# A change to a kernel

A Trainium2 kernel in raw Bass. Each change is traced through the code before it is run; then its result is given, and at the end why.

## The inputs

From the reference program:

~~~python
D_MODEL = 1024
BATCH = 1
SEQ = 512
DEPTH = 2
GRID_W = 64
CTX_LEN = 256
EPS = 1e-6
ROPE_BASE = 10000.0
NEG_INF = -1e30
D_MIX = D_MODEL
GROUP_W = D_MIX // 4
MLA_HEADS = 4
MLA_NOPE = 64
MLA_ROPE = 32
MLA_V = GROUP_W // MLA_HEADS
MLA_Q_RANK = D_MODEL // 4
MLA_KV_RANK = D_MODEL // 8
Q_BLOCK = 128
FN_W = GROUP_W
FN_GROUPS = 4
NA_HEADS = 4
NA_HD = GROUP_W // NA_HEADS
NA_WIN_H = 8
NA_WIN_W = 16
NA_QCOL = 16
NA_KCOL = NA_QCOL + NA_WIN_W
CV_W = GROUP_W
CV_K = 31
D_FF = 4 * D_MODEL
IN_WIDTHS = (MLA_Q_RANK, MLA_KV_RANK, MLA_ROPE, GROUP_W, GROUP_W, GROUP_W, FN_W, 2 * CV_W)
D_IN = MLA_Q_RANK + MLA_KV_RANK + MLA_ROPE + 3 * GROUP_W + FN_W + 2 * CV_W
kernel_name = "hybrid_mla_fnet_natten_conformer_dit"
_drawn_inputs = setup_inputs
def setup_inputs(seed: int = 0) -> dict:
    key = jax.random.key(seed)
    ks = iter(jax.random.split(key, 32))
    def nrm(shape, scale):
        return jax.random.normal(next(ks), shape, jnp.float32) * scale
    def gain(shape):
        return 1.0 + nrm(shape, 0.05)
    L = DEPTH
    return {
        "x": nrm((BATCH, SEQ, D_MODEL), 1.0),
        "c": nrm((BATCH, D_MODEL), 1.0),
        "ctx": nrm((BATCH, CTX_LEN, D_MODEL), 1.0),
        "c_ctx": nrm((D_MODEL,), 1.0),
        "w_mod": nrm((L, D_MODEL, 6 * D_MODEL), 0.5 * D_MODEL ** -0.5),
        "b_mod": nrm((L, 6 * D_MODEL), 0.01),
        "norm1_g": gain((L, D_MODEL)),
        "norm2_g": gain((L, D_MODEL)),
        "w_in": nrm((L, D_MODEL, D_IN), D_MODEL ** -0.5),
        "mla_q_norm": gain((L, MLA_Q_RANK)),
        "mla_w_uq": nrm((L, MLA_Q_RANK, MLA_HEADS * (MLA_NOPE + MLA_ROPE)), MLA_Q_RANK ** -0.5),
        "mla_kv_norm": gain((L, MLA_KV_RANK)),
        "mla_w_ukv": nrm((L, MLA_KV_RANK, MLA_HEADS * (MLA_NOPE + MLA_V)), MLA_KV_RANK ** -0.5),
        "na_rpb": nrm((L, NA_HEADS, 2 * NA_WIN_H - 1, 2 * NA_WIN_W - 1), 0.5),
        "cv_w_dw": nrm((L, CV_K, CV_W), CV_K ** -0.5),
        "cv_b_dw": nrm((L, CV_W), 0.01),
        "cv_ln_g": gain((L, CV_W)),
        "cv_ln_b": nrm((L, CV_W), 0.01),
        "w_out": nrm((L, D_MIX, D_MODEL), D_MIX ** -0.5),
        "w_ff1": nrm((L, D_MODEL, D_FF), D_MODEL ** -0.5),
        "w_ff2": nrm((L, D_FF, D_MODEL), D_FF ** -0.5),
        "final_g": gain((D_MODEL,)),
    }
def setup_inputs(seed=0):
    import zlib
    import numpy as np
    out = dict(_drawn_inputs(seed))
    spreads = {}
    factors = {'ctx': 3.145,
     'b_mod': 2.688,
     'norm1_g': 5.208,
     'mla_q_norm': 8.0,
     'mla_w_uq': 2.798,
     'mla_kv_norm': 8.0,
     'na_rpb': 7.895,
     'cv_b_dw': 8.0,
     'cv_ln_g': 7.353,
     'cv_ln_b': 8.0}
    for name, (base, spread) in spreads.items():
        noise = np.random.default_rng([zlib.crc32(name.encode()), seed]).standard_normal(out[name].shape)
        drawn = base * np.exp(spread * noise) if base else spread * noise
        out[name] = __import__('jax').numpy.asarray(drawn.astype(out[name].dtype))
    for name, factor in factors.items():
        out[name] = (out[name] * factor).astype(out[name].dtype)
    return out
~~~

## The kernel

This version passes the check below. Parts that the changes do not touch are left out, as marked.

~~~python
from contextlib import ExitStack
import concourse.bass as bass
from concourse import mybir
F32 = mybir.dt.float32
F32R = mybir.dt.float32r
ACT = mybir.ActivationFunctionType
ALU = mybir.AluOpType
AX_X = mybir.AxisListType.X
P = 128
D = 1024
KT = D // P
LAT, CTX = 512, 256
T = LAT + CTX
LAYERS = 2
ROWS, COLS = 8, 64
HEADS = 4
HD = 64
FFC = 4
TAPS, HALO = 31, 15
# ... lines 20 to 24 left out
NA_SCALE = HD ** -0.5
WINDOW0 = [0, 64, 192, 256]
VARIANT = [0, 1, 1, 2]
PB, PG1, PG2, PQN, PKVN, PCW, PCB, PLG, PLB = 0, 48, 56, 64, 66, 67, 129, 131, 133
# ... lines 29 to 40 left out
MOD0, MPARTS = 4, 4
def panel_order():
    order = [("in", 0, i) for i in range(16)]
    order += [("modp", 0, c, s) for c in range(MOD0, 12) for s in range(MPARTS)]
    order += [("out", 0, i) for i in range(8)]
    m1 = [("modd", 1, c, s) for c in range(12) for s in range(MPARTS)]
# ... lines 47 to 64 left out
RAWS = 4
# ... lines 66 to 73 left out
def trunk(nc, x, panels, mods, par, w_uq, w_ukv, bias, rope, dft, dft_ch, out):
    ctx = ExitStack()
    with ctx:
# ... lines 77 to 82 left out
        def new(name, shape, dt=F32, size=None):
            n = 4
            for s in shape[1:]:
                n *= s
            o = top[0]
            top[0] += ((size or n) + 31) // 32 * 32
            return at(name, shape, dt, o)
        ROW = T * 4
        X = new("X", [P, KT, T])
        HHI = new("HHI", [P, KT, T], F32R)
        HLO = new("HLO", [P, KT, T], F32R)
        CHI = new("CHI", [P, KT, T], F32R)
        CLO = new("CLO", [P, KT, T], F32R)
        RAW = new("RAW", [P, RAWS, 1024])
        WLO = at("WLO", [P, RAWS, 1024], F32R, places["RAW"])
        WHI = new("WHI", [P, RAWS, 1024], F32R)
        YPAD = new("YPAD", [P, 2, PADW])
        NAQ = new("NAQ", [P, 2, T])
        NAK = new("NAK", [P, 2, T])
        CACC = new("CACC", [P, 2, CONVW])
        BM = new("BM", [P, 3, HEADS, 256])
        CS = new("CS", [P, T])
        CSD = new("CSD", [P, 256])
        IDENT = new("IDENT", [P, P])
        ONES = new("ONES", [P, P])
        PAR = new("PAR", [P, NPAR])
        MODT = new("MODT", [P, LAYERS, 48, 2])
        AC = new("AC", [P, LAYERS, 2, KT, 2])
# ... lines 111 to 116 stand in the diff
        assert base + top[0] <= nc.sbuf_usable_end, (base + top[0], nc.sbuf_usable_end)
        MPRO = [at(f"MPRO{c}", [P, MPARTS, 1024], F32, o) for c, o in enumerate(
            [places["CHI"], places["CHI"] + 16384, places["CHI"] + 32768, places["HHI"]])]
        ACCP = at("ACCP", [P, MOD0, 3, 512], F32, places["HLO"])
        h0 = places["HHI"]
        QT = at("QT", [P, HEADS, T], F32, h0)
        KTT = at("KTT", [P, HEADS, T], F32, h0 + 4 * ROW)
        VM = at("VM", [P, 6, 256], F32, h0 + 8 * ROW)
# ... lines 125 to 128 left out
        QA = at("QA", [P, 2, T], F32, l0)
        WUQ = at("WUQ", [P, 2, 512], F32, l0 + 2 * ROW)
        WUKV = at("WUKV", [P, 512], F32, l0 + 2 * ROW + 4096)
        NAVT = at("NAVT", [P, 2, T], F32, l0 + 4 * ROW)
        SIG = at("SIG", [P, T], F32, l0 + 6 * ROW)
        PTN = at("PTN", [P, 3, 4, P], F32, places["YPAD"])
# ... lines 135 to 139 left out
        FU = at("FU", [P, 2, T], F32, c0 + 4 * ROW)
        KRT = at("KRT", [P, T], F32, c0 + 6 * ROW)
        ROT = at("ROT", [P, T], F32, c0 + 7 * ROW)
        SQC = at("SQC", [P, 2, T], F32, l0 + 6 * ROW)
        RSTD = at("RSTD", [P, T], F32, places["YPAD"])
        PTC = at("PTC", [P, 2, 2, CTX], F32, places["YPAD"])
        XN = at("XN", [P, 2, T], F32, places["NAQ"])
# ... lines 147 to 150 left out
        PTM = [at("PTM0", [P, 6, LAT], F32, places["NAQ"]), at("PTM1", [P, 6, LAT], F32, places["BM"])]
        CTMP = at("CTMP", [P, T], F32, places["CS"])
        OUTT = at("OUTT", [P, 2, LAT], F32, places["NAK"])
        PS = ctx.enter_context(nc.psum_tensor("PS", [P, 8 * 512], F32))
# ... lines 155 to 161 stand in the diff
        hi_done, lo_done, w_used = sem("hi_done"), sem("lo_done"), sem("w_used")
        job_done, pads_ready = sem("job_done"), sem("pads_ready")
        g_free = [sem("g_free0"), sem("g_free1")]
# ... lines 165 to 172 stand in the diff
            ("sq_ready", "sq_used", "ln_done", "rstd_ready", "xn_ready", "hhi_ready",
             "hlo_ready"))
        L2 = range(LAYERS)
        def per_layer(*names):
            return ([sem(f"{n}_l{k}") for k in L2] for n in names)
        (bias_in, rope_in, wu_in, in_evac, glu_done, conv_step, kv_stat, kv_ln, kv_rstd, q_stat, q_ln,
         q_rstd, kvn_ready, qn_ready, kr_part, kr_ready, q_nope, q_part, kt_ready,
         dft_used, cat_hi, cat_lo) = per_layer(
            "bias_in", "rope_in", "wu_in", "in_evac", "glu_done", "conv_step", "kv_stat", "kv_ln",
            "kv_rstd", "q_stat", "q_ln", "q_rstd", "kvn_ready", "qn_ready", "kr_part", "kr_ready", "q_nope",
            "q_part", "kt_ready", "dft_used", "cat_hi", "cat_lo")
        dft_in = [[sem(f"dft_in{s}_l{k}") for s in range(2)] for k in L2]
        (mean_done, cen_done, csq_done, var_done, cln_done, crstd_done, cn_done) = per_layer(
            "mean_done", "cen_done", "csq_done", "var_done", "cln_done", "crstd_done", "cn_done")
        def per_att(n):
            return [[sem(f"{n}_{a}_l{k}") for a in ("na", "mla")] for k in L2]
        (s_ready, s_bias, nm_ready, exp_done, ri_ready, pn_ready, t_ready, pt_ready, pt_used) = (
            per_att(n) for n in ("s_ready", "s_bias", "nm_ready", "exp_done", "ri_ready", "pn_ready", "t_ready",
                                 "pt_ready", "pt_used"))
        hid_hi, hid_lo = per_layer("hid_hi", "hid_lo")
        out_ready, out_sent = sem("out_ready"), [sem("out_sent0"), sem("out_sent1")]
        def pcol(l, c, n=1):
            return PAR[:, l * PL + c:l * PL + c + n]
# ... lines 196 to 213 left out
        def units(l, a):
# ... lines 215 to 218 left out
            return [u for h in range(HEADS) for u in
# ... lines 220 to 222 left out
        S_RING, T_RING, P_RING = [3, 2], [2, 1], 3
        def s_at(a, u, n):
            return PS[:, (512, 1024)[a] * (u % S_RING[a]):][:, 0:n]
        def t_at(a, u, n):
            return bank[3 + u % 2][:, 0:n] if a == 0 else PS[:, 2048:2048 + n]
        def av_at(a, c):
            return bank[(5, 6)[a] + c]
# ... lines 230 to 233 left out
        def split_ahead(l, idx, last_chunk):
            turns = FFC - 1 if last_chunk else 0
# ... lines 236 to 243 left out
        def _(sp):
            def load(i, p, n):
                sp.dma_start(RAW[:, i, :], panels[p, :, :]).then_inc(raw_in[i], 16)
            def place_free(p, j=0, pe=0, dv=0):
                if ORDER[p] == "modd":
                    sp.wait_ge(mod_step, j * (4 * dv) + 4 * (ON_DVE[p] + 1))
# ... lines 250 to 257 left out
            for c in range(MOD0):
                sp.dma_start(MPRO[c][:], mods[MPARTS * c:MPARTS * (c + 1)].rearrange("s p m -> p s m")).then_inc(
# ... lines 260 to 290 left out
        def _(act):
# ... lines 292 to 294 left out
            def mod_copy(c):
                if c == MOD0:
                    act.wait_ge(row_zero, 1)
                act.wait_ge(w_used, P_MOD + MPARTS * (c - MOD0 + 1))
                act.activation(MODROW[0:2, :], MODACC[0:2, :], ACT.Copy).then_inc(mod_row, 1)
# ... lines 300 to 311 left out
            def modulate(k, l, n, w):
                act.wait_ge(ac_ready, 2 * l + n + 1)
                for kt in range(KT):
# ... lines 315 to 317 left out
                    for v, (a, b) in enumerate(spans(w)):
                        sh = MODT[:, l, (SH1, SH2)[n] + kt, v:v + 1]
                        ac = AC[:, l, n, kt, v:v + 1]
                        act.activation(HT[:, kt % 2, a:b], XN[:, kt % 2, a:b], ACT.Identity, bias=sh, scale=ac)
                        last = act.activation(HHI[:, kt, a:b], XN[:, kt % 2, a:b], ACT.Identity, bias=sh, scale=ac)
                    last.then_inc(hhi_ready, 1)
            def cat_tile(l, f, pieces):
# ... lines 325 to 327 left out
                for a, b, src, func, kw, perm in pieces:
                    for dst in (CTMP[:, a:b], CHI[:, c, a:b]):
                        if perm:
                            dst = dst.rearrange("p (c r) -> p c r", r=ROWS)
                        last = act.activation(dst, src, func, **kw)
                last.then_inc(cat_hi[l], 1)
            def attention(l, a):
                us = units(l, a)
                f = (4, 6)[a]
                def probs(u):
                    h, q, c = us[u]
                    n = CTX if c else (LAT, T)[a]
# ... lines 340 to 345 left out
                def turned(u):
                    h, q, c = us[u]
                    act.wait_ge(t_ready[l][a], u + 1)
                    if a == 0:
                        n = CTX if c else LAT
                        if u >= P_RING:
                            act.wait_ge(pt_used[l][a], u - P_RING + 1)
                        dst = PTN[:, u % P_RING, 0:n // P, :]
                        src = t_at(a, u, n).rearrange("p (t q) -> p t q", q=P)
# ... lines 355 to 361 stand in the diff
                    act.activation(dst, src, ACT.Copy).then_inc(pt_ready[l][a], 1)
                def finish(hh):
                    act.wait_ge(pt_used[l][a], (hh + 1) * (len(us) // 2 if a == 0 else 4 if l == 0 else 2))
                    pieces = [(0, LAT, av_at(a, 0), ACT.Copy, {}, False)]
                    if l == 0:
                        pieces.append((LAT, T, av_at(a, 1)[:, 0:CTX], ACT.Copy, {}, False))
                    cat_tile(l, f + hh, pieces)
                lag = 2
# ... lines 370 to 381 stand in the diff
            def conv_squares(l):
                w = T if l == 0 else LAT
                for ct in range(2):
                    act.wait_ge(cen_done[l], ct + 1)
                    for a, b in spans(w):
                        s = 0 if a == 0 else CTX0 - LAT
                        last = act.activation(SQC[:, ct, a:b], CACC[:, ct, a + s:b + s], ACT.Square)
                    last.then_inc(csq_done[l], 1)
# ... lines 390 to 392 left out
                act.activation(RSTDC[:, 0:w], STAT[:, 0:w], ACT.Ln, bias=EPSC, scale=1.0 / 256).then_inc(cln_done[l], 1)
                act.wait_ge(cln_done[l], 1)
                act.activation(RSTDC[:, 0:w], RSTDC[:, 0:w], ACT.Exp, scale=-0.5).then_inc(crstd_done[l], 1)
# ... lines 396 to 402 stand in the diff
                        pieces.append((LAT, T, CACC[:, ct, CTX0:CTX0 + CTX], ACT.Silu, kw, False))
                    cat_tile(l, ct, pieces)
            act.wait_ge(par_in, 16)
# ... lines 406 to 411 left out
            for l in L2:
# ... lines 413 to 419 left out
                for i in range(16):
# ... lines 421 to 425 left out
                    src = G[n % 2][:, 0:wt]
                    if tile == "kr":
                        continue
# ... lines 429 to 431 left out
                    if tile[0] == "a":
                        act.activation(CACC[:, ct, 0:wt], src, ACT.Copy).then_inc(free, 1)
                    elif tile[0] == "g":
                        if ct:
                            act.wait_ge(glu_done[l], 1)
                        act.activation(SIG[:, 0:wt], src, ACT.Sigmoid).then_inc(free, 1)
                    elif tile == "kv":
                        act.activation(KVA[:, 0:wt], src, ACT.Copy)
                        act.activation(RKV[:, 0:wt], src, ACT.Square).then_inc(free, 1)
                    elif tile[0] == "q":
                        act.activation(QA[:, ct, 0:wt], src, ACT.Copy)
                        act.activation(SQQ[:, ct, 0:wt], src, ACT.Square).then_inc(free, 1)
                    else:
                        dst, sc = {"f": (FU, 1.0), "nq": (NAQ, NA_SCALE), "nk": (NAK, 1.0), "nv": (NAVT, 1.0)}[tile[:-1]]
                        act.activation(dst[:, ct, 0:wt], src, ACT.Copy, scale=sc).then_inc(free, 1)
# ... lines 447 to 460 left out
                for h in range(HEADS):
                    last = act.activation(KTT[64:96, h, :], KRT[64:96, :], ACT.Copy)
                last.then_inc(kt_ready[l], 1)
                for i, job in enumerate(JOBS[l]):
                    n = G_JOB[l] + i
                    if job[:2] == "ab":
                        continue
# ... lines 468 to 472 left out
                    elif job[0] == "q":
                        act.activation(QT[0:64, j, 0:w], G[n % 2][0:64, 0:w], ACT.Copy).then_inc(q_nope[l], 1)
                    else:
                        V = VM if job[:2] == "vm" else VN
# ... lines 477 to 479 left out
                        conv_squares(l)
                    if job == "q0":
                        conv_rstd(l)
# ... lines 483 to 490 stand in the diff
                    act.dma_start(DFT[:, s % 2, :], dft[s]).then_inc(dft_in[l][s % 2], 16)
                if l == 0:
                    mod_copy(7)
                for ct in range(2):
                    n = G_DFT[l] + ct
                    act.wait_ge(job_done, JD[l] + len(JOBS[l]) + ct + 1)
                    pieces = [(0, LAT, G[n % 2][:, 0:LAT], ACT.Copy, dict(scale=(LAT * HD) ** -0.5), False)]
                    if l == 0:
                        pieces.append((LAT, T, G[n % 2][:, LAT:T], ACT.Copy, dict(scale=(CTX * HD) ** -0.5), False))
# ... lines 500 to 513 left out
                def chunk(l, j, last_chunk):
                    w = T if l == 0 else LAT
                    steps = FF_STEPS[l]
                    for idx, (kind, i) in enumerate(steps):
                        q = P_FF[l] + idx + AHEAD
                        nxt = split_ahead(l, idx, last_chunk)
# ... lines 520 to 523 left out
                        if kind == "m":
                            continue
# ... lines 526 to 535 left out
                        elif last_chunk and i > KT:
                            square(2 * l + 2, i - KT - 1, w, n - 1 + 16 * (FFC - 1))
                    if last_chunk:
# ... lines 539 to 544 left out
        def _(pe):
            def three(dst, wk, k_slot, hi, lo, kt, w, start, stop):
                wcol = slice(wk * P, (wk + 1) * P)
                for wt, xt, first, last in ((WHI, hi, True, False), (WHI, lo, False, False), (WLO, hi, False, True)):
                    for a, b in spans(w):
                        mm = pe.matmul(dst[:, a:b], wt[:, k_slot, wcol], xt[:, kt, a:b], start=start and first,
                                       stop=stop and last)
                return mm
# ... lines 553 to 563 stand in the diff
                mod_total(c, ACC, [[0], [1]])
            def mod_panel(m):
                p, s = P_MOD + m, m % MPARTS
                pe.wait_ge(raw_in[p % RAWS], 16 * (p // RAWS + 1))
                if s == 0:
                    pe.wait_ge(mod_done, MOD0 + m // MPARTS)
                for kk in range(2):
                    mm = pe.matmul(MODACC[0:2, :], CSILU[:, 2 * s + kk, :], RAW[:, p % RAWS, 512 * kk:512 * (kk + 1)],
                                   start=(s == 0 and kk == 0), stop=(s == MPARTS - 1 and kk == 1))
                mm.then_inc(w_used, 1)
            def mod_turn(c):
                pe.wait_ge(mod_row, c - MOD0 + 1)
                for i in range(4):
                    mm = pe.transpose(MODTP[:, i * P:(i + 1) * P], MODROW[:, i * P:(i + 1) * P], IDENT[:])
                mm.then_inc(mod_col, 1)
            def stat(k, kt, w):
                pe.wait_ge(sq_ready, KT * k + kt + 1)
                for a, b in spans(w):
                    mm = pe.matmul(STAT[:, a:b], ONES[:], SQ[:, kt % 2, a:b], start=(kt == 0), stop=(kt == KT - 1))
# ... lines 583 to 589 stand in the diff
                        pe.wait_ge(exp_done[l][a], u - S_RING[a] + 1)
                    q0 = (LAT if c else 0) + q * P
                    if a == 0:
                        hp = slice(HD * (h % 2), HD * (h % 2) + HD)
                        lhs = NAQ[hp, h // 2, q0:q0 + P]
                        keys = [(0, LAT, T)] if c else [(0, WINDOW0[q], WINDOW0[q] + 256), (256, LAT, T)]
                        src = [(o, NAK[hp, h // 2, x0:x1]) for o, x0, x1 in keys]
                    else:
                        lhs = QT[0:96, h, q0:q0 + P]
                        keys = [(0, LAT, T)] if c else [(0, 0, LAT), (LAT, LAT, T)]
                        src = [(o, KTT[0:96, h, x0:x1]) for o, x0, x1 in keys]
                    S = s_at(a, u, 768 if a else 512)
                    for o, k in src:
                        mm = pe.matmul(S[:, o:o + k.shape[-1]], lhs, k, start=True, stop=True)
                    mm.then_inc(s_ready[l][a], 1)
                def turn(u):
                    h, q, c = us[u]
                    n = (CTX if c else (LAT, T)[a]) // P
                    pe.wait_ge(pn_ready[l][a], u + 1)
                    if u >= T_RING[a]:
                        pe.wait_ge(pt_ready[l][a], u - T_RING[a] + 1)
                    tp = t_at(a, u, n * P)
                    for t in range(n):
                        mm = pe.transpose(tp[:, t * P:(t + 1) * P], PEXP[:, u % P_RING, t * P:(t + 1) * P], IDENT[:])
                    mm.then_inc(t_ready[l][a], 1)
                def values(u):
                    h, q, c = us[u]
                    pe.wait_ge(pt_ready[l][0], u + 1)
                    if u >= per:
                        pe.wait_ge(cat_hi[l], 5)
                    if c:
                        tiles = [4, 5]
                    else:
                        tiles = {0: [0, 1], 1: [6, 7], 2: [7, 8], 3: [2, 3]}[q] + [4, 5]
                    dst = av_at(0, int(c))[HD * (h % 2):HD * (h % 2) + HD, q * P:(q + 1) * P]
                    for t, vt in enumerate(tiles):
# ... lines 626 to 654 stand in the diff
                        if s % 6 == 5:
                            mod_turn(8 + s // 6)
            def conv_mean(l):
                w = T if l == 0 else LAT
                pe.wait_ge(conv_step[l], 2 * TAPS)
                for ct in range(2):
                    for a, b in spans(w):
                        s = 0 if a == 0 else CTX0 - LAT
                        mm = pe.matmul(STAT[:, a:b], ONES[:], CACC[:, ct, a + s:b + s], start=(ct == 0), stop=(ct == 1))
                mm.then_inc(mean_done[l], 1)
            def conv_variance(l):
                w = T if l == 0 else LAT
                pe.wait_ge(cen_done[l], 2)
                for ct in range(2):
                    pe.wait_ge(csq_done[l], ct + 1)
                    for a, b in spans(w):
                        mm = pe.matmul(STAT[:, a:b], ONES[:], SQC[:, ct, a:b], start=(ct == 0), stop=(ct == 1))
# ... lines 672 to 676 left out
            for c in range(MOD0):
                pe.wait_ge(mpro_dve, (c + 1) * (KT + len(V1_DVE)))
                pe.wait_ge(mpro_pool, (c + 1) * (2 * len(V1_POOL) - 1))
                mod_total(c, ACCP[:, c], [[0], [1, 2]])
            for l in L2:
                w = T if l == 0 else LAT
                k = 2 * l
                for i in range(16):
# ... lines 685 to 695 left out
                    if TILES[i] == "q1":
                        pe.wait_ge(*in_sq(l, "kv"))
                        for a, b in spans(T):
                            mm = pe.matmul(STAT[:, a:b], ONES[:], RKV[:, a:b], start=True, stop=True)
                        mm.then_inc(kv_stat[l], 1)
                    if TILES[i] == "f1":
                        pe.wait_ge(*in_sq(l, "q1"))
                        pe.wait_ge(kv_ln[l], 1)
                        for ct in range(2):
                            for a, b in spans(w):
                                mm = pe.matmul(STAT[:, a:b], ONES[:], SQQ[:, ct, a:b], start=(ct == 0), stop=(ct == 1))
# ... lines 707 to 710 left out
                for i, job in enumerate(JOBS[l]):
# ... lines 712 to 714 left out
                    dst = G[n % 2]
                    if job[:2] == "kn":
                        for a, b in spans(T):
                            mm = pe.matmul(dst[0:64, a:b], WUKV[:, 64 * j:64 * j + 64], KVA[:, a:b], start=True, stop=True)
                    elif job[:2] == "vm":
                        for t in range(3):
                            mm = pe.matmul(dst[:, 256 * t:256 * t + 256], KVA[:, (3 * j + t) * P:(3 * j + t + 1) * P],
                                           WUKV[:, 256:512], start=True, stop=True)
                    elif job[0] == "q":
                        if j == 0:
                            pe.wait_ge(qn_ready[l], 1)
                        for ct in range(2):
                            for a, b in spans(w):
                                mm = pe.matmul(dst[:, a:b], WUQ[:, ct, P * j:P * j + P], QA[:, ct, a:b], start=(ct == 0),
                                               stop=(ct == 1))
                    elif job[:2] == "vn":
                        for t in range(3):
                            vt = 3 * j + t
# ... lines 733 to 777 left out
                pe.wait_ge(cat_hi[l], 4)
                attention(l, 0)
                if l == 0:
                    pe.wait_ge(mod_done, 12)
                attention(l, 1)
                k = 2 * l + 1
                for m in range(KT):
# ... lines 785 to 787 left out
                    for f, kt in enumerate(CAT_ORDER):
# ... lines 789 to 796 left out
                def chunk(l, j, last_chunk):
                    w = T if l == 0 else LAT
                    steps = FF_STEPS[l]
                    for idx, (kind, i) in enumerate(steps):
                        p = P_FF[l] + idx
                        if kind == "m":
                            continue
# ... lines 804 to 818 left out
                        if last_chunk and i >= KT + 2:
                            stat(2 * l + 2, i - KT - 2, w)
                    if last_chunk:
# ... lines 822 to 826 left out
        @block.vector
        def _(dve):
            def split_lo(i, p):
# ... lines 830 to 843 stand in the diff
                        n = 2 * kk + v
                        src = RAW[:, p % RAWS, 512 * kk:512 * (kk + 1)]
# ... lines 846 to 852 stand in the diff
                            dve.scalar_tensor_tensor(ACC[:, v, :], src, cs, ACC[:, v, :], ALU.mult,
                                                     ALU.add).then_inc(mod_step, 1)
            def coef(l, n):
                for v in range(2):
                    last = dve.scalar_tensor_tensor(AC[:, l, n, :, v], MODT[:, l, (SC1, SC2)[n]:(SC1, SC2)[n] + KT, v], 1.0,
                                                    pcol(l, (PG1, PG2)[n], KT), ALU.add, ALU.mult)
                last.then_inc(ac_ready, 1)
            def normalize(k, w):
                dve.wait_ge(rstd_ready, k + 1)
                for kt in range(KT + 1):
                    if kt < KT:
                        if kt >= 2:
                            dve.wait_ge(hhi_ready, KT * k + kt - 1)
                        dve.tensor_tensor(XN[:, kt % 2, 0:w], X[:, kt, 0:w], RSTD[:, 0:w], ALU.mult).then_inc(
# ... lines 867 to 872 left out
            def cat_low(l, f):
                w = T if l == 0 else LAT
                c = CAT_ORDER[f]
                dve.wait_ge(cat_hi[l], f + 1)
                dve.tensor_tensor(CLO[:, c, 0:w], CTMP[:, 0:w], CHI[:, c, 0:w].bitcast(F32), ALU.subtract).then_inc(
                    cat_lo[l], 1)
            def residual(l, m, n, gate, w):
                for v, (a, b) in enumerate(spans(w)):
                    last = dve.scalar_tensor_tensor(X[:, m, a:b], G[n % 2][:, a:b], MODT[:, l, gate + m, v:v + 1],
                                                    X[:, m, a:b], ALU.mult, ALU.add)
                last.then_inc(g_free[n % 2], 1)
            def attention(l, a):
                us = units(l, a)
                per = len(us) // 2
                def maxima(u):
                    h, q, c = us[u]
                    n = CTX if c else (LAT, T)[a]
                    dve.wait_ge(s_ready[l][a], u + 1)
                    S = s_at(a, u, n)
                    if a == 0 and not c:
                        dve.tensor_tensor(S[:, 0:256], S[:, 0:256], BM[:, VARIANT[q], h, :], ALU.add).then_inc(
                            s_bias[l][0], 1)
                        dve.wait_ge(s_bias[l][0], len([1 for x in us[:u + 1] if not x[2]]))
                    if a == 0:
                        dve.tensor_reduce(NMX[:, a, u:u + 1], S, AX_X, ALU.max, negate=True).then_inc(nm_ready[l][a], 1)
                    else:
                        dve.tensor_reduce(RIN[:, a, u:u + 1], S, AX_X, ALU.max, negate=True).then_inc(s_bias[l][1], 1)
                        dve.wait_ge(s_bias[l][1], u + 1)
                        dve.tensor_scalar(NMX[:, a, u:u + 1], RIN[:, a, u:u + 1], MLA_SCALE, None, ALU.mult).then_inc(
                            nm_ready[l][a], 1)
                def norm(u):
                    h, q, c = us[u]
                    n = CTX if c else (LAT, T)[a]
                    dve.wait_ge(exp_done[l][a], u + 1)
                    dve.reciprocal(RIN[:, a, u:u + 1], SUM[:, a, u:u + 1]).then_inc(ri_ready[l][a], 1)
                    dve.wait_ge(ri_ready[l][a], u + 1)
                    pr = PEXP[:, u % P_RING, 0:n]
# ... lines 910 to 924 stand in the diff
                dve.wait_ge(*in_sq(l, f"a{ct}"))
                dve.wait_ge(*in_sq(l, f"g{ct}"))
                y = YPAD[:, ct, HALO:HALO + LAT].rearrange("p (r c) -> p c r", r=ROWS)
                last = dve.tensor_tensor(y, CACC[:, ct, 0:LAT].rearrange("p (c r) -> p c r", r=ROWS),
                                         SIG[:, 0:LAT].rearrange("p (c r) -> p c r", r=ROWS), ALU.mult)
                if l == 0:
                    last = dve.tensor_tensor(YPAD[:, ct, CTX0 + HALO:CTX0 + HALO + CTX], CACC[:, ct, LAT:T],
                                             SIG[:, LAT:T], ALU.mult)
                last.then_inc(glu_done[l], 1)
            def conv_tap(l, at):
                ct, tap = CONV_ORDER[at]
                wide = CONVW if l == 0 else LAT
                acc, y = CACC[:, ct, 0:wide], YPAD[:, ct, tap:tap + wide]
                if tap == 0:
                    dve.wait_ge(glu_done[l], ct + 1)
                    dve.tensor_scalar(acc, y, pcol(l, PCW + ct), pcol(l, PCB + ct), ALU.mult, ALU.add).then_inc(
                        conv_step[l], 1)
                else:
                    dve.wait_ge(conv_step[l], CONV_ORDER.index((ct, tap - 1)) + 1)
                    dve.scalar_tensor_tensor(acc, y, pcol(l, PCW + 2 * tap + ct), acc, ALU.mult, ALU.add).then_inc(
                        conv_step[l], 1)
            def conv_center(l):
                w = T if l == 0 else LAT
                dve.wait_ge(mean_done[l], 1)
                for ct in range(2):
                    for a, b in spans(w):
                        s = 0 if a == 0 else CTX0 - LAT
                        y = CACC[:, ct, a + s:b + s]
                        last = dve.scalar_tensor_tensor(y, STAT[:, a:b], -1.0 / 256, y, ALU.mult, ALU.add)
                    last.then_inc(cen_done[l], 1)
            def conv_low(l):
                w = T if l == 0 else LAT
                dve.wait_ge(crstd_done[l], 1)
                for ct in range(2):
                    for a, b in spans(w):
                        s = 0 if a == 0 else CTX0 - LAT
# ... lines 961 to 969 stand in the diff
            turns = []
            for n in range(KT):
                turns.append((0, n))
                if n < len(V1_DVE):
                    turns.append((1, V1_DVE[n]))
            for c in range(MOD0):
                dve.wait_ge(mpro_in[c], 16)
                for n, (v, kt) in enumerate(turns):
                    src = MPRO[c][:, kt // 2, 512 * (kt % 2):512 * (kt % 2 + 1)]
                    before = [i for i in range(n) if turns[i][0] == v]
                    if before:
                        dve.wait_ge(mpro_dve, c * len(turns) + before[-1] + 1)
                        dve.scalar_tensor_tensor(ACCP[:, c, v, :], src, CSILU[:, kt, v:v + 1], ACCP[:, c, v, :],
                                                 ALU.mult, ALU.add).then_inc(mpro_dve, 1)
                    else:
# ... lines 985 to 994 stand in the diff
                w = T if l == 0 else LAT
                k = 2 * l
                if l == 1:
                    dve.wait_ge(mod_done, 24)
# ... lines 999 to 1001 left out
                for i in range(16):
# ... lines 1003 to 1011 left out
                    if tile == "kr":
                        dve.wait_ge(rope_in[l], 16)
                        dve.wait_ge(w_used, ON_PE[p] + 1)
                        dve.tensor_tensor(KRT[64:96, :], G[n % 2][64:96, 0:T], CS[64:96, :], ALU.mult)
                        dve.tensor_tensor(ROT[64:96, :], G[n % 2][96:128, 0:T], CS[96:128, :], ALU.mult).then_inc(
                            g_free[n % 2], 1)
                        dve.wait_ge(g_free[n % 2], n // 2 + 1)
                        dve.tensor_tensor(KRT[64:96, :], KRT[64:96, :], ROT[64:96, :], ALU.add).then_inc(kr_ready[l], 1)
                    if tile == "f0":
                        dve.wait_ge(kv_rstd[l], 1)
                        dve.scalar_tensor_tensor(KVA[:], KVA[:], pcol(l, PKVN), RKV[:], ALU.mult, ALU.mult).then_inc(
                            kvn_ready[l], 1)
                    if tile == "nq0":
                        dve.wait_ge(q_rstd[l], 1)
                        for ct in range(2):
                            last = dve.scalar_tensor_tensor(QA[:, ct, 0:w], QA[:, ct, 0:w], pcol(l, PQN + ct),
                                                            SQQ[:, 0, 0:w], ALU.mult, ALU.mult)
                        last.then_inc(qn_ready[l], 1)
                conv_center(l)
                for i, job in enumerate(JOBS[l]):
                    n = G_JOB[l] + i
                    j = int(job[-1])
                    if job[0] == "q":
# ... lines 1035 to 1037 left out
                        dve.tensor_tensor(QT[64:96, j, 0:w], G[n % 2][64:96, 0:w], CS[64:96, 0:w], ALU.mult)
                        dve.tensor_tensor(ROT[64:96, 0:w], G[n % 2][96:128, 0:w], CS[96:128, 0:w], ALU.mult).then_inc(
                            g_free[n % 2], 1)
                        dve.wait_ge(g_free[n % 2], n // 2 + 1)
                        dve.tensor_tensor(QT[64:96, j, 0:w], QT[64:96, j, 0:w], ROT[64:96, 0:w], ALU.add).then_inc(
                            q_part[l], 2)
                        if j == HEADS - 1:
                            conv_low(l)
                    elif job[:2] == "ab":
                        dve.wait_ge(job_done, JD[l] + i + 1)
# ... lines 1048 to 1058 stand in the diff
                    coef(0, 1)
                for p in range(P_OUT[l], P_OUT[l] + AHEAD):
                    split_lo(p % RAWS, WEIGHTS[p])
                attention(l, 1)
# ... lines 1063 to 1072 left out
                def chunk(l, j, last_chunk):
                    w = T if l == 0 else LAT
                    steps = FF_STEPS[l]
                    for idx, (kind, i) in enumerate(steps):
                        q = P_FF[l] + idx + AHEAD
                        nxt = split_ahead(l, idx, last_chunk)
                        if nxt and nxt[0]:
                            split_lo(q % RAWS, j * (2 * KT) + nxt[1])
                        elif nxt:
                            mod_partial(q, nxt[1] % MPARTS, nxt[1], j)
                        if kind == "m":
                            continue
                        n = G_FF[l] + i
                        if i < KT:
                            dve.wait_ge(hid_hi[l], j * KT + (i + 1))
                            dve.tensor_tensor(CLO[:, i, 0:w], SQF[:, i % 2, 0:w], CHI[:, i, 0:w].bitcast(F32),
                                              ALU.subtract).then_inc(hid_lo[l], 1)
# ... lines 1090 to 1097 stand in the diff
            dve.wait_ge(rstd_ready, 4 + 1)
            for kt in range(KT):
                if kt >= 2:
                    dve.wait_ge(out_sent[kt % 2], 16 * (kt // 2))
                dve.scalar_tensor_tensor(OUTT[:, kt % 2, :], X[:, kt, 0:LAT], PAR[:, PF + kt:PF + kt + 1], RSTD[:, 0:LAT],
                                         ALU.mult, ALU.mult).then_inc(out_ready, 1)
        @block.gpsimd
        def _(pool):
            pool.memset(IDENT[:], 0.0).then_inc(consts, 1)
            pool.wait_ge(consts, 1)
            pool.affine_select(out=IDENT[:], in_=IDENT[:], compare_op=ALU.not_equal, fill=1.0, base=0,
# ... lines 1109 to 1111 left out
            for c in range(MOD0):
                pool.wait_ge(mpro_in[c], 16)
                for n, kt in enumerate(V1_POOL):
                    src = MPRO[c][:, kt // 2, 512 * (kt % 2):512 * (kt % 2 + 1)]
                    dst = ACC[:, 0, :] if n else ACCP[:, c, 2, :]
                    if n:
                        pool.wait_ge(mpro_pool, step)
                    pool.tensor_scalar(dst, src, CSILU[:, kt, 1:2], None, ALU.mult).then_inc(mpro_pool, 1)
                    step += 1
                    if n:
                        pool.wait_ge(mpro_pool, step)
                        pool.tensor_tensor(ACCP[:, c, 2, :], ACCP[:, c, 2, :], dst, ALU.add).then_inc(mpro_pool, 1)
# ... lines 1124 to 1127 left out
def kernel(**inputs):
# ... lines 1129 to 1154 left out
    mods = packed["mod", 0][:MOD0].reshape(MOD0 * MPARTS, P, 1024)
    for p, (name, l, *at) in enumerate(panel_order()):
# ... lines 1157 to 1170 left out
    uq = a["mla_w_uq"].reshape(LAYERS, 2, P, HEADS, 96)
    uq = np.concatenate([uq, uq[..., 64 + swap]], -1).transpose(0, 2, 1, 3, 4).reshape(LAYERS, P, 2, 512)
    ukv = a["mla_w_ukv"].reshape(LAYERS, P, HEADS, 2, HD).transpose(0, 1, 3, 2, 4).reshape(LAYERS, P, 512)
    bias = np.empty((LAYERS, P, 3, HEADS, 256), np.float32)
    qc, qr = np.repeat(np.arange(16), ROWS), np.tile(np.arange(ROWS), 16)
    kc, kr = np.repeat(np.arange(32), ROWS), np.tile(np.arange(ROWS), 32)
    for v, block in enumerate((0, 1, 3)):
# ... lines 1178 to 1181 left out
        rows = kr[None, :] - qr[:, None] + 7
# ... lines 1183 to 1214 left out
~~~

## The check

Each version is built for the chip and then run in the instruction-level simulator with its race detector on. The run must end, and the outputs must be finite and agree with the reference within bounds. A version can fail by a data race, a semaphore race, a deadlock, NaN or inf, wrong values, a read of memory that it has not written, or a refusal by the build. The simulator fills memory that was never written with NaN and refuses most reads of bytes that still belong to an earlier tile.

## Change 1, to the kernel above

~~~diff
--- before.py
+++ after.py
@@ -111,6 +111,7 @@
         CSILU = new("CSILU", [P, KT, 2])
         MODROW = new("MODROW", [P, 512])
         ACC = new("ACC", [P, 2, 512])
+        MT = new("MT", [P, 2, 4])
         NMX = new("NMX", [P, 2, 24])
         SUM = new("SUM", [P, 2, 24])
         RIN = new("RIN", [P, 2, 24])
@@ -155,7 +156,7 @@
         G = [PS[:, 0:1024], PS[:, 1024:2048]]
         bank = [PS[:, 512 * b:512 * (b + 1)] for b in range(8)]
         STAT = PS[:, 2048:2048 + T]
-        MODACC, MODTP, MODSUM = bank[7], bank[7], bank[7][:, 0:8].rearrange("p (i v) -> p i v", v=2)
+        MODACC, MODTP, MODSUM = bank[7], bank[7], [bank[7], bank[6]]
         def sem(name):
             return ctx.enter_context(nc.semaphore(name))
         raw_in = [sem(f"raw_in{i}") for i in range(RAWS)]
@@ -165,8 +166,9 @@
         par_in, x_in, const_in, c_ready, row_zero, ones_set, consts = (
             sem(n) for n in ("par_in", "x_in", "const_in", "c_ready", "row_zero", "ones_set", "consts"))
         mpro_in = [sem(f"mpro_in{c}") for c in range(MOD0)]
-        mpro_dve, mpro_pool, mod_step, mod_row, mod_col, mod_done = (
-            sem(n) for n in ("mpro_dve", "mpro_pool", "mod_step", "mod_row", "mod_col", "mod_done"))
+        mpro_dve, mpro_pool, mod_step, mod_row, mod_col, mod_diag, mod_part, mod_done = (
+            sem(n) for n in ("mpro_dve", "mpro_pool", "mod_step", "mod_row", "mod_col", "mod_diag", "mod_part",
+                             "mod_done"))
         ac_ready = sem("ac_ready")
         sq_ready, sq_used, ln_done, rstd_ready, xn_ready, hhi_ready, hlo_ready = (
             sem(n) for n in
@@ -355,7 +357,7 @@
                     else:
                         n = CTX if c else T
                         if h >= 2 and q == 0:
-                            act.wait_ge(pt_used[l][a], (2 * (h - 2) + (2 if c else 1)) if l == 0 else h - 1)
+                            act.wait_ge(pt_used[l][a], (2 * (h - 2) + (1 if c else 2)) if l == 0 else h - 1)
                         big = PTC[:, h % 2, :, :] if c else PTM[h % 2][:, :, :]
                         dst = big[:, :, q * P:(q + 1) * P]
                         src = t_at(a, u, n).rearrange("p (t q) -> p t q", q=P)
@@ -370,12 +372,14 @@
                 per = len(us) // 2
                 if a == 0:
                     act.wait_ge(conv_step[l], 2 * TAPS)
-                for s in range(len(us) + 5):
+                for s in range(len(us) + (5 if a == 0 else 8)):
+                    if a == 1 and s in (per + 6, 2 * per + 7):
+                        finish(0 if s < 2 * per else 1)
                     if s < len(us):
                         probs(s)
                     if 0 <= s - lag < len(us):
                         turned(s - lag)
-                    if s - 4 in (per - 1, 2 * per - 1):
+                    if a == 0 and s - 4 in (per - 1, 2 * per - 1):
                         finish((s - 4) // per)
                     if l == 0 and a == 0 and s % 6 == 4 and s < 24:
                         mod_copy(8 + s // 6)
@@ -396,7 +400,9 @@
             def conv_tiles(l):
                 act.wait_ge(q_part[l], 2 * HEADS)
                 for ct in range(2):
-                    act.wait_ge(cn_done[l], ct + 1)
+                    if l == 0 and ct:
+                        mod_copy(6)
+                    act.wait_ge(cn_done[l], 2)
                     kw = dict(bias=pcol(l, PLB + ct), scale=pcol(l, PLG + ct))
                     pieces = [(0, LAT, CACC[:, ct, 0:LAT].rearrange("p (r c) -> p c r", r=ROWS), ACT.Silu, kw, True)]
                     if l == 0:
@@ -483,8 +489,6 @@
                     if l == 0 and i % 6 == 3:
                         mod_copy(MOD0 + i // 6)
                 conv_tiles(l)
-                if l == 0:
-                    mod_copy(6)
                 slices = 5 if l == 0 else 4
                 for s in range(2, slices):
                     act.wait_ge(dft_used[l], s - 1)
@@ -553,11 +557,9 @@
             def mod_total(c, acc, sources):
                 if not isinstance(c, int) or c >= 1:
                     pe.wait_ge(mod_done, c)
-                for i in range(4):
-                    for v in range(2):
-                        for n, a in enumerate(sources[v]):
-                            mm = pe.matmul(MODSUM[:, i, v:v + 1], acc[:, a, i * P:(i + 1) * P], ONES[:, 0:1],
-                                           start=(n == 0), stop=(n == len(sources[v]) - 1))
+                for v in range(2):
+                    for n, a in enumerate(sources[v]):
+                        mm = pe.matmul(MODSUM[v], ONES[:], acc[:, a, :], start=(n == 0), stop=(n == len(sources[v]) - 1))
                 mm.then_inc(mod_col, 1)
             def mod_late(c):
                 pe.wait_ge(mod_step, c * (4 * MPARTS) - 4 * MPARTS * (12 - 1))
@@ -583,7 +585,7 @@
                 mm.then_inc(sq_used, 1)
             def attention(l, a):
                 us = units(l, a)
-                per = len(us) // 2
+                per, ph = len(us) // 2, len(us) // HEADS
                 def scores(u):
                     h, q, c = us[u]
                     if u >= S_RING[a]:
@@ -626,29 +628,37 @@
                         mm = pe.matmul(dst, VN[:, vt, HD * h:HD * h + HD], PTN[:, u % P_RING, t, :],
                                        start=(t == 0), stop=(t == len(tiles) - 1))
                     mm.then_inc(pt_used[l][0], 1)
-                def values_head(u):
-                    h, q, c = us[u]
-                    if q != (1 if c else 3):
-                        return
-                    pe.wait_ge(pt_ready[l][1], u + 1)
-                    if h >= 2:
-                        pe.wait_ge(cat_hi[l], 7)
-                    tiles = [4, 5] if c else range(6)
-                    n = CTX if c else LAT
-                    src = PTC[:, h % 2, :, :] if c else PTM[h % 2]
-                    dst = av_at(1, int(c))[HD * (h % 2):HD * (h % 2) + HD, 0:n]
-                    for t, vt in enumerate(tiles):
-                        mm = pe.matmul(dst, VM[:, vt, HD * h:HD * h + HD], src[:, t, :], start=(t == 0),
-                                       stop=(t == len(tiles) - 1))
-                    mm.then_inc(pt_used[l][1], 1)
+                def values_head(s):
+                    for h in range(HEADS):
+                        r = s - (h * ph + 6 + (h >= 2))
+                        if not 0 <= r < ph:
+                            continue
+                        if r == 0:
+                            pe.wait_ge(pt_ready[l][1], h * ph + 4)
+                            if h == 2:
+                                pe.wait_ge(cat_hi[l], 7)
+                        rows = slice(HD * (h % 2), HD * (h % 2) + HD)
+                        if l == 0 and r == 3:
+                            pe.wait_ge(pt_ready[l][1], h * ph + 6)
+                            for t in (4, 5):
+                                mm = pe.matmul(av_at(1, 1)[rows, 0:CTX], VM[:, t, HD * h:HD * h + HD],
+                                               PTC[:, h % 2, t - 4, :], start=(t == 4), stop=(t == 5))
+                            mm.then_inc(pt_used[l][1], 1)
+                        for t in [[r], {0: [0, 1], 1: [2, 3], 2: [4], 3: [5]}.get(r)][ph == 4]:
+                            mm = pe.matmul(av_at(1, 0)[rows, 0:LAT], VM[:, t, HD * h:HD * h + HD], PTM[h % 2][:, t, :],
+                                           start=(t == 0), stop=(t == 5))
+                        if r == ph - 1:
+                            mm.then_inc(pt_used[l][1], 1)
                 la, lb = 2, 3
-                for s in range(len(us) + lb):
+                for s in range(len(us) + (lb if a == 0 else 7)):
                     if s < len(us):
                         scores(s)
                     if 0 <= s - la < len(us):
                         turn(s - la)
-                    if 0 <= s - lb < len(us):
-                        (values, values_head)[a](s - lb)
+                    if a == 1:
+                        values_head(s)
+                    elif 0 <= s - lb < len(us):
+                        values(s - lb)
                     if l == 0 and a == 0 and s < 24:
                         if s % 6 < 4:
                             mod_panel(16 + 4 * (s // 6) + s % 6)
@@ -830,14 +840,32 @@
                 dve.wait_ge(hi_done, p + 1)
                 dve.tensor_tensor(WLO[:, i, :], RAW[:, i, :], WHI[:, i, :].bitcast(F32),
                                   ALU.subtract).then_inc(lo_done, 1)
-            def mod_finish(l, c, cc, turned=False):
+            def mod_turned(c):
                 dve.wait_ge(mod_col, c + 1)
-                src = MODTP.rearrange("p (i r) -> p i r", r=P) if turned else MODSUM
                 for v in range(2):
-                    last = dve.tensor_tensor(MODT[:, l, bass.ds(4 * cc, 4), v], src[:, :, v],
+                    last = dve.tensor_tensor(MODT[:, 0, 4 * c:4 * c + 4, v], MODTP.rearrange("p (i r) -> p i r", r=P)[:, :, v],
+                                             pcol(0, PB + 4 * c, 4), ALU.add)
+                last.then_inc(mod_done, 1)
+            def mod_finish(l, c, cc, acc, count):
+                dve.wait_ge(mod_col, c + 1)
+                for v in range(2):
+                    last = dve.tensor_tensor(acc[:, v, :].rearrange("p (i r) -> p i r", r=P),
+                                             MODSUM[v].rearrange("p (i r) -> p i r", r=P),
+                                             IDENT[:].unsqueeze(1).broadcast_to([P, 4, P]), ALU.mult)
+                last.then_inc(mod_diag, 1)
+                dve.wait_ge(mod_diag, count + 1)
+                for v in range(2):
+                    last = dve.tensor_reduce(MT[:, v, :], acc[:, v, :].rearrange("p (i r) -> p i r", r=P), AX_X, ALU.add)
+                last.then_inc(mod_part, 1)
+                dve.wait_ge(mod_part, count + 1)
+                for v in range(2):
+                    last = dve.tensor_tensor(MODT[:, l, bass.ds(4 * cc, 4), v], MT[:, v, :],
                                              PAR[:, bass.ds(l * PL + PB + 4 * cc, 4)], ALU.add)
                 last.then_inc(mod_done, 1)
             def mod_partial(p, s, m, j):
+                c = m // MPARTS
+                if s == 0 and m:
+                    mod_finish(1, j * 3 + (12 + c - 1), j * 3 + (c - 1), ACC, j * 3 + (MOD0 + c - 1))
                 dve.wait_ge(raw_in[p % RAWS], j * (16 * len(FF_STEPS[0]) // RAWS) + 16 * (p // RAWS + 1))
                 for kk in range(2):
                     for v in range(2):
@@ -846,7 +874,7 @@
                         cs = CSILU[:, 2 * s + kk, v:v + 1]
                         if s == 0 and kk == 0:
                             if v == 0:
-                                dve.wait_ge(mod_col, j * 3 + (12 + m // MPARTS))
+                                dve.wait_ge(mod_done, j * 3 + (12 + c))
                             dve.tensor_scalar(ACC[:, v, :], src, cs, None, ALU.mult).then_inc(mod_step, 1)
                         else:
                             dve.wait_ge(mod_step, j * 48 + (4 * m + n - 1))
@@ -910,15 +938,15 @@
                     dve.tensor_scalar(pr, pr, RIN[:, a, u:u + 1], None, ALU.mult).then_inc(pn_ready[l][a], 1)
                 if a == 0:
                     dve.wait_ge(bias_in[l], 16)
-                for s in range(len(us) + 5):
+                for s in range(len(us) + (5 if a == 0 else 8)):
                     if s < len(us):
                         maxima(s)
                     if 1 <= s <= len(us):
                         norm(s - 1)
-                    if s - 4 in (per - 1, 2 * per - 1):
-                        cat_low(l, (4, 6)[a] + (s - 4) // per)
+                    if s in ((per + 3, 2 * per + 3) if a == 0 else (per + 7, 2 * per + 7)):
+                        cat_low(l, (4, 6)[a] + (0 if s < 2 * per else 1))
                     if l == 0 and a == 0 and s % 6 == 5 and s < 24:
-                        mod_finish(0, 8 + s // 6, 8 + s // 6, True)
+                        mod_turned(8 + s // 6)
             def glu(l, ct):
                 if ct == 0:
                     dve.wait_ge(pads_ready, l + 1)
@@ -961,9 +989,6 @@
                         y = CACC[:, ct, a + s:b + s]
                         last = dve.tensor_tensor(y, y, RSTDC[:, a:b], ALU.mult)
                     last.then_inc(cn_done[l], 1)
-                dve.wait_ge(cn_done[l], 2)
-                for ct in range(2):
-                    cat_low(l, ct)
             dve.memset(ONES[:], 1.0).then_inc(ones_set, 1)
             dve.memset(MODROW[:], 0.0).then_inc(row_zero, 1)
             dve.wait_ge(c_ready, 1)
@@ -985,10 +1010,10 @@
                         dve.tensor_scalar(ACCP[:, c, v, :], src, CSILU[:, kt, v:v + 1], None, ALU.mult).then_inc(
                             mpro_dve, 1)
                 if c:
-                    mod_finish(0, c - 1, c - 1)
+                    mod_finish(0, c - 1, c - 1, ACCP[:, c - 1], c - 1)
             for p in range(AHEAD):
                 split_lo(p, p)
-            mod_finish(0, MOD0 - 1, MOD0 - 1)
+            mod_finish(0, MOD0 - 1, MOD0 - 1, ACCP[:, MOD0 - 1], MOD0 - 1)
             dve.wait_ge(mod_done, 4)
             coef(0, 0)
             for l in L2:
@@ -1048,11 +1073,11 @@
                         dve.tensor_copy(AB[0][:, j, :], G[n % 2][:, 0:256])
                         dve.tensor_copy(AB[1][:, j, :], G[n % 2][:, 256:512]).then_inc(g_free[n % 2], 1)
                     if l == 0 and i % 6 == 5:
-                        mod_finish(0, MOD0 + i // 6, MOD0 + i // 6, True)
-                for ct in range(2):
-                    cat_low(l, 2 + ct)
+                        mod_turned(MOD0 + i // 6)
+                for f in range(4):
+                    cat_low(l, f)
                 if l == 0:
-                    mod_finish(0, 7, 7, True)
+                    mod_turned(7)
                 attention(l, 0)
                 if l == 0:
                     dve.wait_ge(mod_done, 12)
@@ -1090,8 +1115,8 @@
                         else:
                             dve.wait_ge(w_used, j * (2 * KT) + (ON_PE[P_FF[l]] + i + 1))
                             residual(l, i - KT, n, GT2, w)
-                        if l == 0 and i in (4, 9, 14):
-                            mod_finish(1, j * 3 + (12 + i // 5), j * 3 + i // 5)
+                        if l == 0 and last_chunk and i == 14:
+                            mod_finish(1, 23, 11, ACC, MOD0 + 11)
                 with dve.Fori(0, FFC - 1) as j:
                     chunk(l, j, False)
                 chunk(l, FFC - 1, True)
~~~

### Trace

1. Hunks in order:
- MT, 32 bytes per partition.
- MODSUM becomes whole banks 7 and 6.
- Semaphores mod_diag and mod_part.
- ACT `turned`: pt_used counts swapped.
- ACT and DVE attention loops: len+8 steps for a=1, `finish` and `cat_low` moved.
- conv_tiles: cn_done 2, mod_copy(6) between the two tiles.
- mod_total: ONES as stationary, N=512.
- values_head spread over steps.
- mod_finish: diagonal, reduce, add; mod_turned split off.
- mod_partial: calls mod_finish and waits mod_done.
- conv_low loses cat_low; `for f in range(4)` after the jobs.
- FF: one mod_finish at i == 14 of the last chunk.

2. mod_total arithmetic. `pe.matmul(MODSUM[v], ONES[:], acc[:, a, :]` puts the column sums of 512 values on all 128 partitions, 2048 bytes, one bank. DVE multiplies by IDENT broadcast over i, so acc[p, v, i, r] survives only at r = p; the add over X leaves MT[p, v, i] = sum[128i+p]. That is the old layout of MODT. One PSUM input and one SBUF input is legal on VectorE. Sources [[0],[1,2]] accumulate v=1 in bank 6 alone, so the two groups share no zero region.

3. Who makes IDENT before DVE reads it? Pool runs `affine_select` on IDENT before its prologue products. PE waits `mpro_pool` before mod_total(0), and DVE waits mod_col. Pool's cores each work in order, and the mpro_pool count comes from completed later instructions. The lines holding any consts wait on PE are left out. The printed chain already puts IDENT first.

4. Overwriting acc: DVE writes acc after `dve.wait_ge(mod_col, c + 1)`, so PE has read it. The reduce follows mod_diag count+1, the add follows mod_part count+1. Prologue counts are 0..3, waits 1..4. Pool's scratch ACC[:, 0] is a different buffer from ACCP. MT is rewritten only after the next mod_col, which PE gives after `pe.wait_ge(mod_done, c)`. Ordered.

5. Banks 6 and 7: STAT is 2048..2815, banks 4 and 5; G is banks 0 to 3. MODACC and MODTP keep bank 7, and mod_panel waits mod_done 4 first. In layer 0's FF, bank 6 was last read by ACT's final `finish`, before the out projection. No collision is seen.

6. FF counts. Chunk k of layer 1 needs mod_col 13+k, count 4+k, mod_done 13+k. At m=4, j=0: mod_finish(1, 12, 0, ACC, 4), then a wait for mod_done 13. At m=8: c=13, count 5. Last: mod_finish(1, 23, 11, ACC, 15). DVE later waits mod_done 24 = 12 + 12.

7. Does `if s == 0 and m:` skip chunk 2 of each j? If m=0 recurred inside j=1, its wait for mod_done 15 would see 14 and stop. The call uses q = P_FF+idx+AHEAD, so near the end of a pass the panel belongs to the next pass; numbered 12 it gives c=3, mod_finish(1, j*3+14, j*3+2, ACC, j*3+6) and a wait for j*3+15, all consistent. The body of split_ahead and FF_STEPS is left out, so the printed lines do not settle it. The final call at i == 14 only for last_chunk matches such a spill. A residual doubt remains.

8. Does the earlier mod_finish deadlock with PE? The old mod_partial waited mod_col j*3+12+c at the same place, and mod_finish waits for the same value; mod_late has not moved. After it mod_done rises, which PE's next mod_total needs. No new cross wait.

9. MLA values, layer 0, ph=6. Head 0 runs s=6..11, head 1 s=12..17, head 2 s=19..24, head 3 s=25..30; the loop ends at s=30. Head 0, r=0 waits pt_ready 4 (turn of unit 3 at s=5); r=3 waits 6 (unit 5, turned at s=7). Context increments first, latent at r=5, so pt_used is 2h+1 then 2h+2. ACT's new counts match: head 2 latent waits 2, context 1; head 3 latent waits 4, context 3. Old count order (latent before context) agrees with units q=0..3 preceding the context pair.

10. Layer 1, ph=4: lists [0,1],[2,3],[4],[5], start at t=0, stop at t=5, one increment per head. Heads run s=6..9, 10..13, 15..18, 19..22; the end is 22. Head 2 waits 1, head 3 waits 2, by `h - 1`. The `.get(r)` None for r≥4 is never selected with ph=6.

11. finish(0): ACT s=per+6=18 waits pt_used 4, given by PE at s=17. PE's head 2 waits cat_hi 7 at s=19, after scores(19) and turn(17). The DVE cat_low at s=19 needs cat_hi 7, issued before probs(18). For layer 1: ACT 14, PE 15, DVE 15, all below 2*per=16, so index 0 holds. finish(1) is at 31 or 23, the last trip. The open latent group in bank 6 is not disturbed by the context group in bank 7, and heads of a pair use different quadrants.

12. First write of bank 6 by MLA: pt_ready[l][1] comes after ACT's NA finish(1), so the old read has ended. Bank 7 is covered by `pe.wait_ge(mod_done, 12)`.

13. Moved cat_low(0), cat_low(1). If cat_tile for ct=1 waits cat_lo 1 (left out), ACT stalls until DVE leaves the jobs. DVE's jobs contain mod_turned(6), needing ACT's mod_copy(6): that now stands before the second cat_tile, so the circle is open. Remaining DFT loads wait behind it, but the ab jobs precede the DFT products. mod_copy(7) comes later, and mod_turned(7) after cat_low(3).

14. The removed cat_hi waits also held DVE's AB copies behind ACT's conv reads of CACC. AB's place is left out, so no overlap is shown. CTMP lies over CS; ACT waits q_part 8 first. cn_done 2 covers both tiles. CLO slots are written after cat_hi.

15. Forecast: the printed counts, banks and orders all close. The riskiest new access is the diagonal write into acc, closed by `dve.wait_ge(mod_col, c + 1)`; the leftover risks are the unseen panel numbering in step 7 and the place of AB. A pass is expected.

Verdict before the run: it passes the check (chance of passing: 77 in 100).

### Result

The version passed the check.

## Why change 1 passed

A near version deadlocked:

~~~text
DeadlockException: Deadlock detected!
simulate(): machine quiescent with 30 timeline(s) still parked — deadlock:
  core 0 I-10726: parked on SemWait { wait: SyncWait { sync_type: semaphore, id: 137, ant_name: Some("hlo_ready"), wait_mode: sem_ge_imm, wait_value: Some(24), wait_reg: None }, receive_overhead_ns: 35 }
  core 0 I-10744: parked on SemWait { wait: SyncWait { sync_type: semaphore, id: 106, ant_name: Some("w_used"), wait_mode: sem_ge_reg, wait_value: None, wait_reg: Some("SP_tmp_140") }, receive_overhead_ns: 0 }
[cut]
~~~

From that version to this one:

~~~diff
--- before.py
+++ after.py
@@ -635,9 +635,10 @@
                             continue
                         if r == 0:
-                            pe.wait_ge(pt_ready[l][1], h * ph + ph)
+                            pe.wait_ge(pt_ready[l][1], h * ph + 4)
                             if h == 2:
                                 pe.wait_ge(cat_hi[l], 7)
                         rows = slice(HD * (h % 2), HD * (h % 2) + HD)
                         if l == 0 and r == 3:
+                            pe.wait_ge(pt_ready[l][1], h * ph + 6)
                             for t in (4, 5):
                                 mm = pe.matmul(av_at(1, 1)[rows, 0:CTX], VM[:, t, HD * h:HD * h + HD],
~~~

The easiest place to break was the MLA value products, where PE waits for transposes that PE itself must issue first. In layer 0 `ph` is 6, and head 0 starts at s=6. There `turn(s - la)` has issued units 0 to 4, so ACT can raise `pt_ready` to 5 at most.

The line `pe.wait_ge(pt_ready[l][1], h * ph + 4)` asks for 4, which suffices for the latent units. The context tiles wait for 6 at r == 3, s=9, after unit 5 was turned at s=7.

The near version asked `h * ph + ph`, that is 6, at s=6. `turn(5)` comes at s=7 on the same in-order queue, so PE waits for its own later instruction. In layer 1 `ph` is 4 and both forms ask the same, so layer 0 is where it stops.

The message's printed waits, `hlo_ready` at 24 and `w_used` through a register, are likely engines waiting for later work that a stopped PE never allows; its shown part does not name `pt_ready`. The rule comes from the code: a wait must not need an instruction behind it on its own queue.

The trace in hindsight. The forecast was right. Step 9 decided it: it set the wait of 4 against unit 3 turned at s=5, and the wait of 6 against unit 5 turned at s=7, the order the near version broke. Recounted: last trips 30 for PE, 31 and 23 for ACT; `mod_finish` counts 4 to 15; `mod_done` reaching 24. Steps 7, 13 and 14 rested partly on left-out lines (`split_ahead`, `cat_tile`, the place of AB), and step 3 noted that any `consts` wait on PE is left out. The pass settles these doubts for the simulator: the panel numbering does not stall, and the moved `cat_low` calls neither deadlock nor race. On a chip: not run.

To carry over. When an engine's work is spread over the steps of a software pipeline, compare each wait value at its first trip with what that same engine has already issued, for each layer's unit count.
